# A change to a kernel

A Trainium2 kernel in Tile. Each change is traced through the code before it is run; then its result is given, and at the end why.

## The inputs

From the reference program:

~~~python
D_MODEL = 1024
BATCH = 1
SEQ = 1024
DEPTH = 1
ATTN_HEADS = 4
HEAD_DIM = 64
V_HEAD_DIM = 2 * HEAD_DIM
ATTN_WIDTH = ATTN_HEADS * V_HEAD_DIM
QK_WIDTH = ATTN_HEADS * 2 * HEAD_DIM
ROT_DIM = HEAD_DIM // 4
ROPE_THETA = 500000.0
Q_BLOCK = 128
LAMBDA_INIT_SCALE = 0.1
SSM_WIDTH = D_MODEL // 2
SSM_GROUP = 16
SSM_GROUPS = SSM_WIDTH // SSM_GROUP
SSM_STATE = 64
DT_MIN = 1e-3
DT_MAX = 1e-1
EPS = 1e-6
IN_SIZES = (QK_WIDTH, QK_WIDTH, ATTN_WIDTH, ATTN_WIDTH, SSM_WIDTH, SSM_WIDTH, D_MODEL, D_MODEL)
IN_WIDTH = sum(IN_SIZES)
IN_OFFSETS = tuple(int(o) for o in np.cumsum(IN_SIZES)[:-1])
kernel_name = "hybrid_diffattn_s5_encoder_block"
~~~

The reference program's inputs, by name, type and shape:

~~~text
x: float32 [1, 1024, 1024]
c: float32 [1, 1024]
positions: int32 [1, 1024]
w_ada: float32 [1, 1024, 3072]
b_ada: float32 [1, 3072]
g_pre: float32 [1, 1024]
w_in: float32 [1, 1024, 5120]
lam_qk: float32 [1, 4, 64]
g_subln: float32 [1, 128]
ssm_lam_re: float32 [1, 2, 32, 64]
ssm_lam_im: float32 [1, 2, 32, 64]
ssm_log_dt: float32 [1, 2, 32]
ssm_b_re: float32 [1, 2, 32, 64, 16]
ssm_b_im: float32 [1, 2, 32, 64, 16]
ssm_c_re: float32 [1, 2, 32, 16, 64]
ssm_c_im: float32 [1, 2, 32, 16, 64]
ssm_d: float32 [1, 512]
w_glu: float32 [1, 512, 512]
b_glu: float32 [1, 512]
w_up_attn: float32 [1, 512, 1024]
w_up_ssm: float32 [1, 512, 1024]
w_out: float32 [1, 1024, 1024]
g_final: float32 [1024]
~~~

## The kernel

This version passes the check below. Parts that the changes do not touch are left out, as marked.

~~~python
import math
from collections import deque
from contextlib import ExitStack
import concourse.bass as bass
import concourse.tile as tile
from concourse import mybir
from concourse._compat import with_exitstack
F32 = mybir.dt.float32
F32R = mybir.dt.float32r
I32 = mybir.dt.int32
AF = mybir.ActivationFunctionType
ALU = mybir.AluOpType
# ... lines 13 to 15 left out
P = 128
D = 1024
S = 1024
KD = D // P
T = 8
# ... lines 21 to 62 left out
):
    nc = tc.nc
    V, A, G, PE, SP = nc.vector, nc.scalar, nc.gpsimd, nc.tensor, nc.sync
# ... lines 66 to 71 left out
    def sub(o, a, b, e=None):
        tt(o, a, b, ALU.subtract, e)
    def ts(o, a, s1, s2, op0, op1=None, e=None):
        if op1 is None:
            (e or V).tensor_scalar(out=o, in0=a, scalar1=s1, scalar2=None, op0=op0)
        else:
            (e or V).tensor_scalar(out=o, in0=a, scalar1=s1, scalar2=s2, op0=op0, op1=op1)
    def stt(o, a, s, b, op0, op1):
        V.scalar_tensor_tensor(out=o, in0=a, scalar=s, in1=b, op0=op0, op1=op1)
    def act(o, i, f, **kw):
        A.activation(out=o, in_=i, func=f, **kw)
    def f32(ap):
        return ap.bitcast(F32)
    def split(hi, lo, src, lo_eng=None):
        act(hi, src, AF.Copy)
        sub(lo, src, f32(hi), lo_eng)
    pp = ctx.enter_context(tc.tile_pool(name="pp", bufs=1, side="left"))
    ps_mm = ctx.enter_context(tc.tile_pool(name="ps_mm", bufs=2, space=PSUM, side="left"))
    dr = ctx.enter_context(tc.tile_pool(name="dr", bufs=1, space=DRAM))
    cst = pp.tile([P, C_W], F32, name="cst")
    ident = cst[:, C_ID:C_ID + P]
    ones = pp.tile([P, 1], F32, name="ones")
    cols = pp.tile([P, 48], F32, name="cols")
    lamc = pp.tile([P, 1], F32, name="lamc")
    silc = pp.tile([P, KD], F32, name="silc")
    CC, CG, CB, CBG, CSUB = 0, 8, 16, 40, 44
    ud = dr.tile([512, S], F32, name="ud")
    yd = dr.tile([512, S], F32, name="yd")
    kd = dr.tile([8, P, 240], F32, name="kd")
    zsd = dr.tile([4, P, S], F32, name="zsd")
    gsd = dr.tile([8, P, S], F32, name="gsd")
    pad = dr.tile([8, P, S], F32, name="pad")
    ofd = dr.tile([4, P, S], F32, name="ofd")
    gad = dr.tile([8, P, S], F32, name="gad")
    zad = dr.tile([4, P, S], F32, name="zad")
    gd = dr.tile([1, D], F32, name="gd")
    w0 = w_in[0]
    OQ, OK, OV, OZA, OU, OZS, OGA, OGS = 0, 512, 1024, 1536, 2048, 2560, 3072, 4096
    GA1 = 4
    YF, YA, YB, YC, YL = 12.0, 2.75, 4.8, 3.2, 3.0
    NPE = (3, 4, 2, 1, 0, 0, 0, 1)
    WN = 16
    plan = []
    for b in range(4):
        plan.append((w0, OU + b * P, 8))
    for b in range(4):
        plan.append((w0, OZS + b * P, 8))
    for b in range(4):
        plan.append((w0, OZA + b * P, 8))
    for m in range(8):
        plan.append((w0, OGS + m * P, 8))
    for m in range(GA1):
        plan.append((w0, OGA + m * P, 8))
    for n in range(2):
        plan.append((w_glu[0], n * 2 * P, 4))
    for m in range(4):
        plan.append((w_up_ssm[0], m * 2 * P, 4))
    for o in (OQ, OK, OV):
        plan.append((w0, o, 8))
    for h in range(1, 4):
        for o in (OQ, OK, OV):
            plan.append((w0, o + h * P, 8))
    for m in range(GA1, 8):
        plan.append((w0, OGA + m * P, 8))
    for m in range(4):
        plan.append((w_up_attn[0], m * 2 * P, 4))
    w_state = {"load": 0, "split": 0, "get": 0, "eng": V}
    w_raw, w_hl = {}, {}
    def w_load(t=None):
        i = w_state["load"]
        if i >= len(plan):
            return
        src, c0, k = plan[i]
        n = 8 * P // k
        if t is None:
            t = pp.tile([P, 8 * P], F32, tag="wr", bufs=2, name="wr")
        SP.dma_start(out=t[:].rearrange("p (k n) -> p k n", k=k), in_=src[:, c0:c0 + n].rearrange("(k p) n -> p k n", p=P))
        w_raw[i] = t
        w_state["load"] += 1
    def w_split():
        i = w_state["split"]
        if i >= len(plan):
            return
# ... lines 155 to 161 stand in the diff
    def w_get(c0=None):
        i = w_state["get"]
        assert c0 is None or plan[i][1] == c0, (i, plan[i][1], c0)
        while w_state["load"] <= i:
            w_load()
        while w_state["split"] <= i:
            w_split()
        w_state["get"] += 1
        return w_hl.pop(i)
    def w_ahead():
        i = w_state["get"]
        while w_state["split"] <= min(i, len(plan) - 1):
            while w_state["load"] <= w_state["split"]:
                w_load()
            w_split()
        while w_state["load"] <= min(i + 1, len(plan) - 1):
            w_load()
    def unit(c0, K, rh, rl, evac, pool=None, w=None, off=0, ahead=(0, 0)):
        wh, wl = w or w_get(c0)
        for hf in range(2):
            ps = (pool or ps_mm).tile([P, 512], F32, tag="mm", name="mm")
            sl = slice(hf * 512, hf * 512 + 512)
            n = 0
            for k in range(K):
                for a, r in ((wh, rh), (wh, rl), (wl, rh)):
                    PE.matmul(out=ps, lhsT=a[:, k, off:off + P], rhs=r[:, k, sl], start=(n == 0), stop=(n == 3 * K - 1))
                    n += 1
                if (hf, k) == ahead:
                    w_ahead()
                yield 0.66
            evac(hf, sl, ps)
    def unit_pair(c0, rh, rl, evacs, pool=None, ahead=(0, 0)):
        w = w_get(c0)
        for b in range(2):
            yield from unit(c0, 4, rh, rl, evacs[b], pool, w, b * P, None if b else ahead)
    def run_all(g):
        for _ in g:
            pass
    def drive(main, fill):
        budget = 0.0
        for q in main:
            budget += q or 0.1
            while budget > 0:
                w = next(fill, None)
                if w is None:
                    budget = 0.0
                else:
                    budget -= w
    def chain(*gs):
        for g in gs:
            yield from g
    def rr_merge(*gs):
        gs = list(gs)
        while gs:
            for g in list(gs):
                if next(g, gs) is gs:
                    gs.remove(g)
                else:
                    yield 0.1
    def rsqrt_gen(pool, ss, n, scale, tg, res):
        v = pool.tile([P, n], F32, tag=tg + "v", name="rqv")
        i = pool.tile([P, n], I32, tag=tg + "i", name="nri")
        y = pool.tile([P, n], F32, tag=tg + "y", name="nry")
        t = pool.tile([P, n], F32, tag=tg + "t", name="nrt")
        res.append(y)
        ts(v, ss, scale, EPS, ALU.mult, ALU.add)
        yield
        ts(i, v[:].bitcast(I32), 1, None, ALU.logical_shift_right)
        yield
        ts(y[:].bitcast(I32), i, -1.0, float(0x5F3759DF), ALU.mult, ALU.add)
        yield
        for _ in range(3):
            mul(t, y, y)
            yield
            stt(t, t, -0.5, v, ALU.mult, ALU.mult)
            yield
            stt(y, t, 1.5, y, ALU.add, ALU.mult)
            yield
    def exp_precise(pool, dst, src, n, tg="ex"):
        xc = pool.tile([P, n], F32, tag=tg + "0", name="ex0")
# ... lines 242 to 308 left out
    def cmul(o_r, o_i, ar, ai, br, bi, t, e=None):
# ... lines 310 to 312 left out
        sub(o_r, o_r, t, e)
        mul(t, ai, br, e)
        add(o_i, o_i, t, e)
    def limit(g, n):
        for _ in range(n):
            if next(g, g) is g:
# ... lines 319 to 322 left out
    def startup():
# ... lines 324 to 326 left out
        xq = tc.alloc_tile_pool(name="xq", bufs=1, side="right")
# ... lines 328 to 343 left out
        def load_x(t):
            xt.append(xq.tile([P, D], F32, tag="x", bufs=T, name="x"))
            SP.dma_start(out=xt[t], in_=xv[t])
        def load_wa(k):
# ... lines 348 to 350 left out
            for a in range(2):
                SP.dma_start(out=w[:, :, a], in_=wav[:, :, a * D + k * P:a * D + k * P + P])
        SP.dma_start(out=cst, in_=cst_in)
# ... lines 354 to 374 left out
        for q in range(4):
            G.dma_start(out=dd[32 * q:32 * q + 32], in_=dv[q].partition_broadcast(32))
        G.dma_start(out=lq, in_=lam_qk[0].partition_broadcast(P))
# ... lines 378 to 388 left out
        def params_copy():
            pr_["pr"] = pr = sm("pr", 3)
            V.tensor_copy(out=pr, in_=pr_.pop("ps")[:, 0:96].rearrange("p (a g) -> p a g", a=3))
# ... lines 392 to 412 left out
        def csq(o_r, o_i, i_r, i_i, t):
# ... lines 414 to 417 left out
            sub(o_r, o_r, t)
            yield
        def grow(tab, n, m, t):
# ... lines 421 to 428 left out
            sub(o_r, o_r, t[0][:, 0:n])
            add(o_i, o_i, t[1][:, 0:n])
            yield
        def seed(tab, m):
            G.memset(tab[:, 0, 0], 1.0)
            G.memset(tab[:, 1, 0], 0.0)
# ... lines 435 to 438 left out
        def params_b():
            mag, sn, co, lr, li, den = (small[k] for k in ("mag", "sn", "co", "lr", "li", "den"))
            are, aim = sb("are"), sb("aim")
# ... lines 442 to 445 left out
            def coef():
# ... lines 447 to 455 left out
                sub(ci, ci, t1)
# ... lines 457 to 474 left out
            def e_pow():
                cur = (co, sn)
                t0 = sb("et0")
                for q in range(8):
# ... lines 479 to 481 left out
                    if q >= 2:
                        es.append(nxt)
                    if q == 1:
                        half.append(nxt)
# ... lines 486 to 507 left out
            def f_gen():
# ... lines 509 to 515 left out
                sub(fi, fi, t1)
# ... lines 517 to 521 left out
            mul(dd, dd, bc(cst[:, C_EYE:C_EYE + 16], 1, [P, 8, 16]), G)
            yield
        def put_tabs():
# ... lines 525 to 527 left out
            act(wt[0:64], small["wn"][0:64], AF.Copy)
            act(wt[64:P], small["wn"][64:P, :, ::-1, :], AF.Copy)
            yield 4.0
            for dst, nm in ((rb, "rbn"), (ra, "ran")):
                src = small[nm]
                act(dst[:, 0], src[:, 0], AF.Copy)
                act(dst[0:64, 1], src[0:64, 1], AF.Copy)
                act(dst[64:P, 1], src[64:P, 1], AF.Copy, scale=-1.0)
                yield 0.1
            tabs.update(wt=wt, rb=rb, ra=ra)
        def lam_gen():
# ... lines 539 to 547 left out
            sub(lamc, le[:, 1:2], le[:, 0:1])
# ... lines 549 to 553 left out
        def params_c():
# ... lines 555 to 557 left out
            for i, (bsrc, csrc) in enumerate(((b_re, c_re), (b_im, c_im))):
                SP.dma_start(out=bn[i], in_=bsrc[0].rearrange("d g p h -> g d (p h)"))
                for d in range(2):
                    SP.dma_start(out=cn[i][:, :, d, :], in_=csrc[0, d].rearrange("(t g) h p -> (g h) t p", t=4))
# ... lines 562 to 564 left out
            G.memset(bz, 0.0)
            yield 4.0
            for i in range(2):
# ... lines 568 to 571 left out
                act(bs[:, i], ps[:].rearrange("p (h g) -> p h g", h=16), AF.Copy)
# ... lines 573 to 576 left out
                act(bc_[:, i, :, :, 1], ps[:].rearrange("p (g h) -> p g h", h=16), AF.Copy)
# ... lines 578 to 580 left out
        def params_d():
# ... lines 582 to 592 left out
            for i in range(2):
                for d in range(2):
                    act(bz[64 * d:64 * d + 64, i, :, d, :], bb[64 * d:64 * d + 64, i].rearrange("p h g -> p g h"), AF.Copy,
# ... lines 596 to 621 left out
        def h_sc(k):
            ps = hps.pop(k)
# ... lines 624 to 658 left out
        def turn(t, k4):
# ... lines 660 to 667 left out
        def ev(t, k4, e):
            o, i = xnT[:, k4 * 4:k4 * 4 + 4, t * P:t * P + P], pss.pop((t, k4))[:].rearrange("p (k j) -> p k j", k=4)
            if e is V:
                V.tensor_copy(out=o, in_=i)
            else:
                act(o, i, AF.Copy)
# ... lines 674 to 677 left out
        def w_hi(i):
            wu[i] = [w_tile(i, "h")]
            act(wu[i][0], w_raw[i], AF.Copy)
        def w_lo(i):
            wu[i].append(w_tile(i, "l"))
            sub(wu[i][1], w_raw.pop(i), f32(wu[i][0]))
            if i < 3:
                w_state["split"] = w_state["get"] = max(i + 1, w_state["get"])
            else:
                w_hl[i] = tuple(t[:].rearrange("p (k n) -> p k n", k=8) for t in wu[i])
                w_state["split"] = i + 1
        hid = {}
        def h_hi(k, hf):
# ... lines 691 to 693 left out
            s, sl = hsc[k], slice(hf * 512, hf * 512 + 512)
# ... lines 695 to 699 left out
        def h_full(k):
            s = hsc.pop(k)
            act(xnT[:, k, :], xnT[:, k, :], AF.Identity, scale=s[:, 1:2], bias=s[:, 0:1])
        def h_lo(k):
            sub(hid["hl"][:, k, :], xnT[:, k, :], f32(hid["hh"][:, k, :]))
# ... lines 705 to 730 left out
        RG = [slice(0, 2), slice(2, 4), slice(4, 6), slice(6, 8)]
        ENG = {"V": V, "A": A}
        steps = {
            "q": sq, "i": silu_c, "a": lambda g: rs_act(RG[g]), "v": lambda g: run_all(rs_vec(RG[g])), "s": scale, "t": turn,
# ... lines 735 to 739 left out
        for s in START.split():
# ... lines 741 to 745 left out
        def u_evac(b):
            t = pp.tile([P, S], F32, tag="stg", bufs=2, name="uT")
            def f(hf, sl, ps):
                tv = t[:].rearrange("p (t j) -> p t j", t=T)[:, 4 - 4 * hf:8 - 4 * hf]
                act(tv[:, ::-1], ps[:].rearrange("p (t j) -> p t j", t=4), AF.Copy)
                if hf == 1:
                    SP.dma_start(out=ud[b * P:b * P + P, :], in_=t)
            return f
        for b in range(3):
            ev = u_evac(b)
            for hf in range(2):
                ev(hf, slice(hf * 512, hf * 512 + 512), upd[b, hf])
        st.release()
        def rest():
            w_state["eng"] = V
            sp2.append(tc.alloc_tile_pool(name="sp2", bufs=1, side="right"))
            s2p.append(tc.alloc_tile_pool(name="s2", bufs=1, side="right"))
            pc = params_c()
            yield next(pc)
# ... lines 765 to 770 left out
    def side_angles(rq):
        pi = rq.tile([P, T], I32, name="pi")
        pf = rq.tile([P, T], F32, name="pf")
        SP.dma_start(out=pi, in_=positions[0].rearrange("(j t) -> j t", t=T))
# ... lines 775 to 783 left out
    def ssm_main(t, ye):
# ... lines 785 to 789 left out
        def outer(o_r, o_i, br, bi, wr, wi, tmp):
            mul(o_r, br, wr)
            mul(tmp, bi, wi)
            sub(o_r, o_r, tmp)
# ... lines 794 to 796 left out
        def stage_a(i):
            g = slice(4 * i, 4 * i + 4)
# ... lines 799 to 806 left out
        def stage_rot(i):
            g = slice(4 * i, 4 * i + 4)
# ... lines 809 to 815 left out
        def stage_r(i):
# ... lines 817 to 819 left out
            act(rt, bc(r8[:, 4 * i:4 * i + 4], 2, [P, 4, P]), AF.Copy)
            G.memset(rt[0:64, :, 0:1], 0.0)
            G.memset(rt[64:P, :, P - 1:P], 0.0)
            for q in range(2):
                f = rr[:, q].rearrange("p g a b -> p g (a b)")
                act(f[:, :, 0:64][:, :, ::-1], f[:, :, 64:P], AF.Copy, scale=1.0 - 2.0 * q)
            d["rt"] = rt
        def stage_u(i):
            ut = hb.tile([P, 4, P], F32, tag="ut", bufs=2, name="ut")
            for q in range(4):
                r0 = (4 * i + q) * 16
                SP.dma_start(out=ut[:, q, :], in_=ud[r0:r0 + 16, :].rearrange("h (t j) -> t h j", t=T))
            st_[i]["ut"] = ut
        def stage_b(i):
# ... lines 834 to 836 left out
            for q in range(2):
# ... lines 838 to 840 left out
                act(gt[:, q], ps[:].rearrange("p (c q) -> p c q", c=4), AF.Copy)
            d.update(gt=gt)
        def stage_k(i):
# ... lines 844 to 853 left out
            act(kf[:, P:240], kp[:, 16:P], AF.Copy)
# ... lines 855 to 857 left out
            SP.dma_start(out=kd[i], in_=kf)
            m = hb.tile([P, 4, P], F32, tag="m", bufs=2, name="m")
            for c4 in range(4):
                src = kd[i, 32 * c4:32 * c4 + 16, :]
                SP.dma_start(out=m[:, c4, :], in_=toeplitz(src))
# ... lines 863 to 869 left out
        def stage_c(i):
# ... lines 871 to 885 left out
            sub(wv[:, 1], wv[:, 1], t1)
# ... lines 887 to 902 left out
        def stage_d(i):
            d = st_.pop(i)
# ... lines 905 to 912 left out
            sub(z[:, 1], z[:, 1], t1)
            return d, z
        def stage_e(i, d, z):
# ... lines 916 to 923 left out
            act(ys, yp, AF.Copy if i < NH - 1 else AF.Gelu_apprx_tanh)
            for c4 in range(4):
                r0 = (4 * i + c4) * 16
                SP.dma_start(out=yd[r0:r0 + 16, :].rearrange("h (t j) -> t h j", t=T), in_=ys[:, c4, :])
        NH = 8
        w_state["eng"] = V
        ang = side_angles(yep)
        next(ang)
# ... lines 932 to 945 left out
        for i in range(NH):
# ... lines 947 to 957 left out
            if prev is not None:
                stage_e(*prev)
            if i in (3, 5, 7):
                SP.dma_start(out=ye[:, (i - 3) // 2], in_=yd[(i - 3) // 2 * P:(i - 1) // 2 * P, :])
# ... lines 962 to 977 left out
    def side_evac(dst, m, func):
        t = pp.tile([P, S], F32, tag="stg", bufs=2, name="side")
        scale = 0.5 if func == AF.Tanh else 1.0
        def f(hf, sl, ps):
            act(t[:, sl], ps, func, scale=scale)
            if hf == 1:
                SP.dma_start(out=dst[m], in_=t)
# ... lines 985 to 1000 left out
    def side_prep(rq, ps2):
        xs = rq.tile([P, 2, T, 2, 64], F32, name="xs")
        G.memset(xs[:, 0], 1.0)
        G.memset(xs[:, 1], 0.0)
        wg = {}
        def load_wg(kk):
            if kk < KD:
                wg[kk] = rq.tile([P, D], F32, tag="wg", bufs=4, name="wg")
                SP.dma_start(out=wg[kk], in_=w_ada[0, kk * P:kk * P + P, 2 * D:3 * D])
        bg = rq.tile([1, D], F32, name="bg")
        SP.dma_start(out=bg, in_=b_ada[0, 2 * D:3 * D].unsqueeze(0))
# ... lines 1012 to 1033 left out
        for kk in range(KD):
            w = wg.pop(kk)
# ... lines 1036 to 1046 left out
        for hf in range(2):
            ps = ps2.tile([1, 512], F32, tag="tp", bufs=2, name="gp")
            PE.matmul(out=ps, lhsT=ones, rhs=acc[:, hf * 512:hf * 512 + 512], start=True, stop=True)
            act(gr[:, hf * 512:hf * 512 + 512], ps, AF.Copy, scale=0.5)
            yield
        SP.dma_start(out=gd, in_=gr)
    SB, SC = 4, 4
    def s2_main():
# ... lines 1055 to 1059 left out
        def load_g(m):
            if m < 8:
                gts[m] = yp.tile([P, S], F32, tag="gt", bufs=3, name="gt")
                SP.dma_start(out=gts[m], in_=gsd[m])
        yq = tc.alloc_tile_pool(name="yq", bufs=1, side="right")
        yh = yq.tile([P, 4, S], F32R, name="yh")
        yl = yq.tile([P, 4, S], F32R, name="yl")
        zts = {}
        def load_z(n):
            if n < 4:
                zts[n] = yq.tile([P, S], F32, tag="zt", bufs=2, name="zt")
                SP.dma_start(out=zts[n], in_=zsd[n])
        co = yp.tile([P, T * 8], F32, name="cos")
        sn = yp.tile([P, T * 8], F32, name="sin")
        yp.tile([P, 120], F32, name="pad")
        G.tensor_copy(out=co, in_=rt["co"])
        G.tensor_copy(out=sn, in_=rt["sn"])
        rt.update(co=co, sn=sn)
        t = yq.tile([P, S], F32, name="yt")
        for r in range(2):
            SP.dma_start(out=t[64 * r:64 * r + 64], in_=yd[3 * P + 64 * r:3 * P + 64 * r + 64, :])
        yield 2.0
        for b in range(3):
            split(yh[:, b], yl[:, b], ye[:, b])
            yield 1.5
        load_z(0)
        load_z(1)
        act(t[0:64], t[0:64], AF.Gelu_apprx_tanh)
        split(yh[:, 3], yl[:, 3], t)
        yield 1000.0
        def glu_ev(n):
            def ev(hf, sl, ps):
                zt = zts[n]
                sg = yq.tile([P, 512], F32, tag="sg", bufs=2, name="sg")
                mul(zt[:, sl], zt[:, sl], (ye[:, n] if n < 3 else t)[:, sl])
                act(sg, ps, AF.Sigmoid, bias=cols[:, CBG + n:CBG + n + 1])
                mul(sg, sg, zt[:, sl])
                split(y2h[:, n, sl], y2l[:, n, sl], sg)
                if hf == 1:
                    load_z(n + 2)
            return ev
        for n in range(0, 4, 2):
            for q in unit_pair(n * P, yh, yl, [glu_ev(n), glu_ev(n + 1)]):
                yield q
            if n == 0:
                for m in range(3):
                    load_g(m)
        yq.release()
        yep.release()
        p2 = tc.alloc_tile_pool(name="p2", bufs=1, side="left")
        cosT = p2.tile([P, S], F32, name="cosT")
        sinT = p2.tile([P, S], F32, name="sinT")
        rt.update(p2=p2, cosT=cosT, sinT=sinT)
        yg = tc.alloc_tile_pool(name="yg", bufs=1, side="right")
        prep = side_prep(yg, ps2)
        pts = {}
        def up_ev(m):
            def ev(hf, sl, ps):
                gt = gts[m]
                if hf == 0:
                    pts[m] = yg.tile([P, S], F32, tag="pt", bufs=2, name="pt")
                stt(pts[m][:, sl], gt[:, sl], 1.0, ps, ALU.add, ALU.mult)
                if hf == 1:
                    A.dma_start(out=pad[m], in_=pts[m])
                    load_g(m + 3)
            return ev
        for m in range(0, 8, 2):
            for q in unit_pair(m * P, y2h, y2l, [up_ev(m), up_ev(m + 1)], ahead=(1, 0)):
                next(prep, None)
                yield q
        run_all(prep)
        yg.release()
        yp.release()
        ps2.release()
    drive(s2_main(), s1_fill)
    p2, cosT, sinT = rt["p2"], rt["cosT"], rt["sinT"]
    po = tc.alloc_tile_pool(name="po", bufs=1, side="right")
    p3 = tc.alloc_tile_pool(name="p3", bufs=1, side="right")
    ps3 = tc.alloc_tile_pool(name="ps_3", bufs=1, space=PSUM, side="right")
    heads = {}
    pend = deque()
    def pop():
        if pend:
            pend.popleft()()
    def flush():
        while pend:
# ... lines 1146 to 1151 stand in the diff
                pop()
            yield q
    def rope_unit(c0, scale, h, finish):
        t = {}
        def ev(hf, sl, ps):
            if hf == 0:
                t["q"] = p3.tile([P, S], F32R, tag="ta", bufs=2, name="rq")
            tq = t["q"]
            lo = tq
            q = f32(tq[:, sl])
            e = V if h == 0 else G
            act(q, ps, AF.Copy, scale=scale)
            def turn():
                sh = p3.tile([P, 512], F32, tag="tb", name="rs")
                V.stream_shuffle(out=sh, in_=q, mask=ROPE_SWAP)
                mul(sh, sh, sinT[:, sl], e)
                mul(q, q, cosT[:, sl], e)
                add(q, q, sh, e)
            def cut():
                if hf == 0:
                    t["h"] = p3.tile([P, S], F32R, tag="tc", name="rh")
                hi = t["h"]
                act(hi[:, sl], q, AF.Copy)
# ... lines 1175 to 1183 stand in the diff
        heads.setdefault(h, {})["qq"] = qq
        def finish(hi, lo, sl):
            for cc in range(2):
                for r, t in enumerate((hi, lo)):
                    SP.dma_start(out=f32(qq[64 * r:64 * r + 64, cc, sl]), in_=f32(t[64 * cc:64 * cc + 64, sl]))
            heads[h]["q_done"] = True
            if h == 0 and sl.start == 0:
                turn_q(0)
        yield from rope_unit(OQ + h * P, 0.125, h, finish)
    def prep_k(h):
        kk = p3.tile([P, 2, S], F32R, tag="kk", bufs=2, name="kk")
        heads[h].update(kk=kk)
        def finish(hi, lo, sl):
            for cc in range(2):
                for r, t in enumerate((hi, lo)):
                    SP.dma_start(out=f32(kk[64 * r:64 * r + 64, cc, sl]), in_=f32(t[64 * cc:64 * cc + 64, sl]))
        yield from rope_unit(OK + h * P, 1.0, h, finish)
    qb_t = {}
    def turn_q(p):
        h, q = divmod(p, 4)
        if h > 3:
            return
        qq = heads[h]["qq"]
        assert heads[h].get("q_done")
        qb_t[p] = qb = p3.tile([P, 2, 256], F32R, tag="qb", bufs=2, name="qb")
        tok = slice(q * 256, q * 256 + 256)
        for r in range(2):
            SP.dma_start(out=f32(qb[64 * r:64 * r + 64]), in_=f32(qq[64 - 64 * r:P - 64 * r, :, tok]))
    def prep_v(h):
        vt = p3.tile([P, S], F32, tag="tv", name="vt")
        heads[h]["vt"] = vt
        def ev(hf, sl, ps):
            act(vt[:, sl], ps, AF.Copy)
        yield from unit(OV + h * P, 8, hh, hl, ev)
    def make_v(h):
        vt = heads[h].pop("vt")
        vh = p3.tile([P, 8, P], F32R, tag="vh", name="vh")
        vl = p3.tile([P, 8, P], F32R, tag="vl", name="vl")
        for hf in range(2):
            ps = ps3.tile([P, 4, P], F32, tag="tp", bufs=2, name="tp")
            for k in range(4):
                PE.transpose(ps[:, k, :], vt[:, (hf * 4 + k) * P:(hf * 4 + k + 1) * P], ident)
            split(vh[:, hf * 4:hf * 4 + 4], vl[:, hf * 4:hf * 4 + 4], ps)
        heads[h].update(vh=vh, vl=vl)
    def load_za(h):
        heads[h]["of"] = pp.tile([P, S], F32, tag="stg", bufs=2, name="of")
        SP.dma_start(out=heads[h]["of"], in_=zad[h])
    def s3_fill():
        for h in range(1, 4):
            yield from prep_q(h)
            yield from prep_k(h)
            yield from prep_v(h)
        yield from lazy_units([(OGA + m * P, gad, m, AF.Tanh) for m in range(GA1, 8)])
    e_t, wt_t = {}, {}
    def qk(g):
# ... lines 1239 to 1245 stand in the diff
        tb = slice(i % 2 * P, i % 2 * P + P)
        nm = po.tile([P, 2], F32, tag="nm", bufs=2, name="nm")
        zz = po.tile([P, 2], F32, tag="zz", bufs=2, name="zz")
        es = []
        for cc in range(2):
            sc = ps3.tile([P, S], F32, tag="sc", bufs=2, name="sc")
            for hf in range(2):
                sl = slice(hf * 512, hf * 512 + 512)
                PE.matmul(out=sc[:, sl], lhsT=H["qq"][:, cc, tok], rhs=H["kk"][:, cc, sl], start=True, stop=False)
                PE.matmul(out=sc[:, sl], lhsT=qb_t[g // 2][:, cc, tb], rhs=H["kk"][:, cc, sl], start=False, stop=True)
            V.tensor_reduce(out=nm[:, cc:cc + 1], in_=sc, axis=AX.X, op=ALU.max, negate=True)
            e = p3.tile([P, S], F32, tag="e", bufs=4, name="e")
            act(e, sc, AF.Exp, bias=nm[:, cc:cc + 1], accum_out=zz[:, cc:cc + 1])
            es.append(e)
        e_t[g] = (es, zz)
        if g % 2 == 0:
            turn_q(g // 2 + 1)
    def mix(g):
        h, i = divmod(g, 8)
        es, zz = e_t[g]
        r = heads[h]["zr"][:, i]
        w = po.tile([P, 1], F32, tag="wm", bufs=2, name="wm")
        V.reciprocal(out=r, in_=zz)
        stt(w, r[:, 1:2], zz[:, 0:1], lamc, ALU.mult, ALU.mult)
        stt(es[0], es[1], w[:, 0:1], es[0], ALU.mult, ALU.add)
        e_t[g] = es[0]
    def transpose_w(g):
        p, s = divmod(g, 2)
        if s == 0:
            wt_t[p] = (p3.tile([P, 8, 256], F32R, tag="wth", name="wth"),
                       p3.tile([P, 8, 256], F32R, tag="wtl", name="wtl"))
        wh, wl = wt_t[p]
        e = e_t.pop(g)
        for hf in range(2):
            ps = ps3.tile([P, 4, P], F32, tag="tp", bufs=2, name="tp")
            for k in range(4):
                kt = hf * 4 + k
                PE.transpose(ps[:, k, :], e[:, kt * P:kt * P + P], ident)
            split(wh[:, hf * 4:hf * 4 + 4, s * P:s * P + P], wl[:, hf * 4:hf * 4 + 4, s * P:s * P + P], ps)
    def pv(p):
        h, q = divmod(p, 4)
        H = heads[h]
        wh, wl = wt_t.pop(p)
        ps = ps3.tile([P, 512], F32, tag="tp", bufs=2, name="pv")
        n = 0
        for kt in range(8):
            for a, r in ((H["vh"], wh), (H["vh"], wl), (H["vl"], wh)):
                PE.matmul(out=ps[:, 0:256], lhsT=a[:, kt, :], rhs=r[:, kt, :], start=(n == 0), stop=(n == 23))
                n += 1
        act(H["o"][:, q * 256:q * 256 + 256], ps[:, 0:256], AF.Copy)
    def o_turn(h):
        H = heads[h]
        o = H["o"]
        H["on"] = on = o[:].rearrange("p (t e) -> p t e", t=8)
        for hf in range(2):
            ps = ps3.tile([P, 4, P], F32, tag="tp", bufs=2, name="tp")
            for k in range(4):
                PE.transpose(ps[:, k, :], o[:, (hf * 4 + k) * P:(hf * 4 + k + 1) * P], ident)
            act(on[:, hf * 4:hf * 4 + 4], ps, AF.Copy)
    def o_norm(h, e=G, big=None):
# ... lines 1306 to 1312 stand in the diff
                jk = p3.tile([P, 512], F32, tag="tb", name="sq")
            else:
# ... lines 1315 to 1322 stand in the diff
        res = []
        for n, _ in enumerate(rsqrt_gen(po, ss, 8, 1.0 / P, "o", res)):
            if n % 3 == 2:
                yield
        rs = res[0]
        mul(rs, rs, zr[:, :, 0])
        mul(on, on, bc(rs[:], 2, [P, 8, P]), e)
        yield
    def o_back(h):
        H = heads.pop(h)
        on, of = H["on"], H["of"]
        pss = []
        for hf in range(2):
            ps = ps3.tile([P, 512], F32, tag="tp", bufs=2, name="tp")
            for k in range(4):
                PE.transpose(ps[:, k * P:k * P + P], on[:, hf * 4 + k, :], ident)
            pss.append(ps)
        for hf, ps in enumerate(pss):
            sl = slice(hf * 512, hf * 512 + 512)
            stt(of[:, sl], ps, cols[:, CSUB:CSUB + 1], of[:, sl], ALU.mult, ALU.mult)
        return of
    def s3_main():
        run_all(with_pend(chain(prep_q(0), prep_k(0), prep_v(0)), 1))
        flush()
        make_v(0)
# ... lines 1348 to 1369 stand in the diff
            fa += FD * (1 - 2 * odd)
            if g < NG:
                qk(g)
            if 1 <= g <= NG:
                mix(g - 1)
            if g >= 3 and odd:
                pv((g - 3) // 2)
            spot(0, g)
            yield fa / 2
            spot(1, g)
            yield fa / 2
            if 1 <= g <= NG:
                transpose_w(g - 1)
# ... lines 1383 to 1391 stand in the diff
    op = tc.alloc_tile_pool(name="op", bufs=1, side="right")
    oh = op.tile([P, 4, S], F32R, name="oh")
    ol = op.tile([P, 4, S], F32R, name="ol")
    sgs, pts = {}, {}
    def load_m(m):
        if m < 8:
            sgs[m] = op.tile([P, S], F32, tag="sg", bufs=3, name="sga")
            SP.dma_start(out=sgs[m], in_=gad[m])
            pts[m] = op.tile([P, S], F32, tag="pt", bufs=3, name="pta")
            SP.dma_start(out=pts[m], in_=pad[m])
    def s3_tail():
        o_turn(3)
        load_za(3)
        norm = o_norm(3, V, op.tile([P, S], F32, tag="pt", bufs=3, name="sq2"))
        next(norm)
        ofl = []
# ... lines 1408 to 1413 stand in the diff
        for h in range(3):
            split(oh[:, h], ol[:, h], ofl[h])
            yield 3.0
        of = o_back(3)
        split(oh[:, 3], ol[:, 3], of)
        yield 1000.0
    drive(s3_tail(), fill3)
    ps3.release()
    hpq[1].release()
    hpq[0].release()
    mp = tc.alloc_tile_pool(name="mp", bufs=1, side="left")
    ps4 = tc.alloc_tile_pool(name="ps_4", bufs=1, space=PSUM, side="right")
    mh = mp.tile([P, 8, S], F32R, name="mh")
    ml = mp.tile([P, 8, S], F32R, name="ml")
    wq = tc.alloc_tile_pool(name="wq", bufs=1, side="left")
    class Pool4:
        @staticmethod
        def tile(*a, **k):
            k["tag"] = "m4"
            return ps4.tile(*a, bufs=6, **k)
    wv = w_out[0].rearrange("(k p) n -> p k n", p=P)
    ov = out[0].rearrange("(j t) d -> t j d", t=T)
    xv = x[0].rearrange("(j t) d -> t j d", t=T)
    wo = []
    def load_wo(hf, pool):
        woh = pool.tile([P, 8, 512], F32R, name="woh")
        wol = pool.tile([P, 8, 512], F32R, name="wol")
        wo.append((woh, wol))
        raws = {}
        def load(j):
            if j < 4:
                raws[j] = wq.tile([P, 8 * P], F32, tag="wor", bufs=2, name="wor")
                SP.dma_start(out=raws[j][:].rearrange("p (k n) -> p k n", k=2),
                             in_=wv[:, 2 * j:2 * j + 2, hf * 512:hf * 512 + 512])
        load(0)
        load(1)
        for j in range(4):
            yield
            split(woh[:, 2 * j:2 * j + 2].rearrange("p k n -> p (k n)"),
                  wol[:, 2 * j:2 * j + 2].rearrange("p k n -> p (k n)"), raws[j])
            load(j + 2)
    wgen = load_wo(0, wq)
    late = []
    def merge_late():
        if late:
            m, sl = late.pop(0)
            split(mh[:, m, sl], ml[:, m, sl], pts[m][:, sl])
            if sl.start > 0:
                load_m(m + 3)
    def merge_ev(m):
        def ev(hf, sl, ps):
            sg, pt = sgs[m], pts[m]
            stt(sg[:, sl], sg[:, sl], 1.0, ps, ALU.add, ALU.mult)
            add(pt[:, sl], pt[:, sl], sg[:, sl], G if m < 7 else V)
            merge_late()
            late.append((m, sl))
        return ev
    for m in range(3):
        load_m(m)
    w_state["eng"] = V
    for m in range(0, 8, 2):
        for n, _ in enumerate(unit_pair(m * P, oh, ol, [merge_ev(m), merge_ev(m + 1)], Pool4)):
            if m == 0 and n == 12 or m in (2, 4) and n in (2, 10):
                next(wgen, None)
    merge_late()
    run_all(wgen)
    op.release()
    po.release()
    fp = tc.alloc_tile_pool(name="fp", bufs=1, side="right")
    xr = []
    for t in range(T):
        a = fp.tile([P, D], F32, tag="xr", bufs=T, name="xr")
        SP.dma_start(out=a, in_=xv[t])
        xr.append(a)
        if t == 0:
            gate = pp.tile([P, D], F32, tag="wh", bufs=2, name="gate")
            SP.dma_start(out=gate, in_=gd[0].partition_broadcast(P))
            wgen = load_wo(1, fp)
            next(wgen)
    gf = pp.tile([P, D], F32, tag="wl", bufs=2, name="gf")
    SP.dma_start(out=gf, in_=g_final.partition_broadcast(P))
# ... lines 1495 to 1508 left out
    def cut(t, hf, lo, n):
        ps = Pool4.tile([P, 512], F32, name="op")
        woh, wol = wo[hf]
        tok = slice(t * P, t * P + P)
        i = 0
        for k in range(8):
            for a, r in ((mh, woh), (mh, wol), (ml, woh)):
                PE.matmul(out=ps[:, 0:n], lhsT=a[:, k, tok], rhs=r[:, k, lo:lo + n], start=(i == 0), stop=(i == 23))
                i += 1
        return ps[:, 0:n]
# ... lines 1519 to 1529 left out
    def finish(t, rs):
        stt(xr[t], xr[t], rs, gf, ALU.mult, ALU.mult)
        SP.dma_start(out=ov[t], in_=xr[t])
    for t in range(T):
        part(t, slice(0, 512), cut(t, 0, 0, 512), 0)
        next(wgen, None)
        ts(cc[:, t:t + 1], sq[:, t, 0:1], 1.0 / D, EPS, ALU.mult, ALU.add)
    for t in range(T - 1):
        part(t, slice(512, D), cut(t, 1, 0, 512), 1)
        rs = inv(t, 1)
        if t < T - 2:
            finish(t, rs)
    t = T - 1
    mul(xg[:, 0:512], xr[t][:, 0:512], gf[:, 0:512], G)
    part(t, slice(512, 768), cut(t, 1, 0, 256), 1)
    finish(T - 2, rs)
    part(t, slice(768, D), cut(t, 1, 256, 256), 2,
# ... lines 1547 to 1549 left out
    act(xg[:, 0:512], xg[:, 0:512], AF.Copy, scale=rs)
    SP.dma_start(out=ov[t][:, 0:512], in_=xg[:, 0:512])
# ... lines 1552 to 1568 left out
def kernel(**inputs):
# ... lines 1570 to 1577 left out
    for name, a in named:
        arrays[f"in_{name}_dram"] = a
        args.append(nc.dram_tensor(f"in_{name}_dram", a.shape, _mybir.dt.from_np(a.dtype), kind="ExternalInput").ap())
    args.append(nc.dram_tensor("out_0_dram", (1, S, D), F32, kind="ExternalOutput").ap())
# ... lines 1582 to 1586 left out
~~~

## The check

Each version is built for the chip and then run in the instruction-level simulator with its race detector on. The run must end, and the outputs must be finite and agree with the reference within bounds. A version can fail by a data race, a semaphore race, a deadlock, NaN or inf, wrong values, a read of memory that it has not written, or a refusal by the build. The simulator fills memory that was never written with NaN and refuses most reads of bytes that still belong to an earlier tile. Tile gives a tile its slot at its first write; tiles of one tag take their slots in the order in which the code first writes them, while other ready work may be reordered; a deadlock over slots is found when the kernel is built.

## Change 1, to the kernel above

~~~diff
--- before.py
+++ after.py
@@ -155,7 +155,12 @@
         r = w_raw.pop(i)
         h = pp.tile([P, 8 * P], F32R, tag="wh", bufs=2, name="wh")
         l = pp.tile([P, 8 * P], F32R, tag="wl", bufs=2, name="wl")
-        split(h, l, r, w_state["eng"])
+        act(h, r, AF.Copy)
+        if w_state["eng"] is G:
+            for j in range(0, 8 * P, 512):
+                sub(l[:, j:j + 512], r[:, j:j + 512], f32(h[:, j:j + 512]), G)
+        else:
+            sub(l, r, f32(h))
         k = plan[i][2]
         w_hl[i] = tuple(t[:].rearrange("p (k n) -> p k n", k=k) for t in (h, l))
         w_state["split"] += 1
@@ -1146,6 +1151,15 @@
             pop()
     def skip():
         pass
+    def pop_turn():
+        while pend:
+            kind, fn = pend.popleft()
+            fn()
+            if kind == "turn":
+                break
+    def pop_cut():
+        if pend and pend[0][0] == "cut":
+            pend.popleft()[1]()
     def with_pend(g, every):
         for n, q in enumerate(g):
             if q is not None and n % every == 0:
@@ -1175,9 +1189,11 @@
                 sub(lo[:, sl], q, f32(hi[:, sl]), e)
                 if h == 0:
                     finish(hi, lo, sl)
-            pend.extend([turn, skip, skip, cut])
-            if hf == 1 and h > 0:
-                pend.append(lambda: finish(t["h"], lo, slice(0, S)))
+            def cut_all():
+                cut()
+                if hf == 1:
+                    finish(t["h"], lo, slice(0, S))
+            pend.extend([turn, skip, skip, cut] if h == 0 else [("turn", turn), ("cut", cut_all)])
         yield from unit(c0, 8, hh, hl, ev)
     def prep_q(h):
         qq = p3.tile([P, 2, S], F32R, tag="qq", bufs=2, name="qq")
@@ -1239,7 +1255,8 @@
         h, i = divmod(g, 8)
         H = heads[h]
         if i == 0:
-            flush()
+            while pend:
+                pop_turn()
             H["o"] = po.tile([P, S], F32, tag="o", bufs=2, name="o")
             H["zr"] = po.tile([P, 8, 2], F32, tag="zr", bufs=2, name="zr")
         tok = slice(i * P, i * P + P)
@@ -1306,7 +1323,6 @@
         H = heads[h]
         on, zr, o = H["on"], H["zr"], H["o"]
         ss = po.tile([P, 8], F32, tag="oss", name="oss")
-        z2 = po.tile([P, 8], F32, tag="wm", bufs=2, name="z2")
         for hf in range(2):
             sl = slice(hf * 512, hf * 512 + 512)
             if big is None:
@@ -1315,8 +1331,12 @@
                 jk = big[:, sl]
             act(jk, o[:, sl], AF.Square)
             yield
+            if hf == 1:
+                z2 = po.tile([P, 8], F32, tag="wm", bufs=2, name="z2")
             V.tensor_reduce(out=ss[:, 4 * hf:4 * hf + 4], in_=jk.rearrange("p (t e) -> p t e", t=4) if big is not None
                             else jk[:].rearrange("p (t e) -> p t e", t=4), axis=AX.X, op=ALU.add)
+            if hf == 0:
+                yield
         mul(z2, zr[:, :, 0], zr[:, :, 0])
         mul(ss, ss, z2)
         yield
@@ -1348,22 +1368,26 @@
         w_state["eng"] = G
         NG = 32
         gens = {}
+        STEPS = ((3, 2), (4, 0), (4, 2), (5, 0), (5, 1), (6, 0), (6, 1), (7, 0), (7, 1))
         def spot(s, g):
             h, i = divmod(g, 8)
-            if g < 8:
+            if 1 <= h < 4 and (i, s) in STEPS:
+                next(gens[h], None)
+            if s == 0:
+                pop_turn()
+            if s == 2 and i >= 5:
+                pop_cut()
+            if (i, s) == (0, 0) and h >= 2:
+                SP.dma_start(out=ofd[h - 2], in_=o_back(h - 2))
+            if not 1 <= h < 4:
                 return
-            if (i, s) == (2, 0) and h < 4:
+            if (i, s) == (2, 0):
                 make_v(h)
-            if (i, s) == (2, 1) and h < 4:
+            if (i, s) == (3, 1):
                 o_turn(h - 1)
                 gens[h] = o_norm(h - 1)
-            elif h in gens and next(gens[h], gens) is gens:
-                gens.pop(h)
-            if (i, s) == (5, 0):
+            if (i, s) == (7, 0):
                 load_za(h - 1)
-            if (i, s) == (6, 0):
-                assert h not in gens
-                SP.dma_start(out=ofd[h - 1], in_=o_back(h - 1))
         for g in range(NG + 2):
             fa, fb = (FA, FB) if g < 24 else (LA, LB)
             odd = g % 2
@@ -1383,9 +1407,9 @@
             yield fb / 2
             spot(2, g)
             yield fb / 2
-    FA, FB, FD = 3.1, 1.0, 1.0
+    FA, FB, FD = 3.2, 1.0, 1.0
     LA, LB = 2.45, 1.0
-    fill3 = with_pend(s3_fill(), 2)
+    fill3 = s3_fill()
     drive(s3_main(), fill3)
     p3.release()
     p2.release()
@@ -1408,6 +1432,7 @@
         for h in range(3):
             ofl.append(op.tile([P, S], F32, tag="sg", bufs=3, name="ofl"))
             SP.dma_start(out=ofl[h], in_=ofd[h])
+        next(norm)
         next(norm)
         yield 3.0
         run_all(norm)
~~~

### Trace

1. The diff, hunk by hunk.
 - `w_split`: `split` is inlined. If the engine is G, the subtraction goes in two 512-column pieces into `l` (tag `wl`).
 - New `pop_turn` and `pop_cut`, which expect `(kind, fn)` tuples in `pend`.
 - `rope_unit`: for h > 0 it queues tuples and puts `finish` inside `cut_all`; for h = 0 the list is as before.
 - `qk`: `flush()` becomes `while pend: pop_turn()`.
 - `o_norm`: `z2` (tag `wm`) is requested later, and one more yield follows the first reduce.
 - `spot`: the timetable `STEPS`; `o_turn` moves to (3,1), `load_za` to (7,0), `o_back` to (0,0) of the next head.
 - FA is 3.2; `fill3` loses `with_pend`; the tail has one more `next(norm)`.

2. `w_split`. `act(h, r, AF.Copy)` writes all of `h`, then pieces j = 0 and 512 cover columns 0–1023 of `l`, exactly 8*P. The operands are SBUF slices, legal for GpSimd, and `f32(hi[:, sl])` is already a form in use. With V, `sub(l, r, f32(h))` passes e=None; the printed assignments of `w_state["eng"]` give V or G, and the definition of `tt` is left out. Nothing goes unwritten.

3. Can a bare function meet `kind, fn = pend.popleft()`? Head 0 queues `[turn, skip, skip, cut]` and runs inside `run_all(with_pend(...,1))`, then `flush()` empties the queue before the loop over g starts. `s3_fill` covers heads 1 to 3 only, so from then on every entry is a tuple. Conversely, `pop()` is called only by `with_pend` and `flush`, both finished by then. The types never mix.

4. Is each head ready in time? A unit costs 16 × 0.66 = 10.56, and a head 31.68. Even g gives 4.2 + 1.0 = 5.2 and odd g 2.2 + 1.0 = 3.2, so two g make 8.4 and eight make 33.6. An evacuation runs at the next() after its last matmul yield.
 - Head 1: q half 0 passes 5.28 in g=1; the turn comes at g=2. q half 1 passes 10.56 in g=2; g=3 pops cut, turn. k half 0 passes 15.84 in g=3; g=4 pops `cut_all` of q, then the turn of k. k half 1 passes 21.12 in g=4; g=5 spot 0 pops cut, turn, and spot 2 (i=5) pops the last `cut_all`. v ends past 31.68 in g=7.
 - Head 2 begins 1.92 ahead: q half 1 passes 42.24 in g=10, `cut_all` of q comes at g=12, and k is finished at g=13.
 - Head 3: `cut_all` of q at g=19. k half 1 passes 84.48 in g=20, its turn is at g=21 and its `cut_all` at g=21 spot 2.

5. `turn_q` asserts `q_done`. It first needs head h at g = 8h−2, that is 6, 14, 22; `q_done` is set at g = 4, 12, 19. `qk(8h)` reads `H["kk"]`, finished at 5, 13, 21. `make_v(h)` at 8h+2 finds `vt` evacuated. After g=21 nothing is queued, so dropping `with_pend` from `fill3` strands no closure.

6. Slots of the rope tags. `tc` has one buffer: the q unit's `t["h"]` is last read by its `finish`, which precedes the k unit's first cut in the queue. `ta` has two: only q and k of a head are live, and the next head's q tile is first written at or after g=8, 16, past both finishes. No slot is requested ahead of its owner's last read.

7. Tag `tb`, one buffer, is shared by the shuffle tile `rs` and the square tile `sq`. Could a turn be traced between a square and its reduce? At (3,2) `act(jk...)` writes half 0; at (4,0) `next(gens[h])` runs the reduce and stops at the new yield, and only after that does `pop_turn` run. At (4,2) half 1 is squared; at (5,0) the reduce again precedes `pop_turn`. `pop_cut` uses no `tb`. Every owner is closed before the following one is written.

8. Count of `o_norm` steps: square, reduce, square, reduce with muls make four. `rsqrt_gen` yields 3 + 9 = 12 times, and n = 2, 5, 8, 11 give four more. The ninth resumes the loop to its end, multiplies `on` and yields. `STEPS` has nine entries, (3,2) to (7,1), and `gens[h]` is made at (3,1). So `on` is normalised before `o_back(h-2)` at (0,0) one head later. `z2` is written by `mul(z2, ...)` and read by the next mul, under the new name position, so its slot in `wm` is short-lived.

9. Lifetimes moved by the later `o_back`. Tag `o` has two buffers: `o(h)` is first written by `pv(4h)` at g = 8h+3, whereas `o(h-2)` is last read by `o_back` at g = 8h. `zr(h)` is first written by `mix` at 8h+1, and `zr(h-2)` is last read at 8(h−1)+7. `o_turn(h-1)` at 8h+3 spot 1 follows the last `pv` of that head at 8h+1. `o_back(2)` falls at g=32, inside `range(34)`, before the tail reads `ofd`. Its `of` is loaded at g=31; the other `stg` slot lets `lazy_units` tiles pass through, each ending with its own DMA.

10. PSUM: `o_back` takes two `tp` tiles, writes both and then reads them; `tp` has two buffers and earlier ones are evacuated in code before it. Bank collisions, which the Trainium skill's PSUM page says the hardware does not arbitrate, are kept off because Tile orders same-bank accesses by two engines and gives live tiles separate banks.

11. Tail: the nexts are square 0 into `big`, then reduce 0 and square 1 through the two calls, then `run_all`. The `pt` tile is read by both reduces before `load_m` can reuse the slot. Head 3's `of` comes from `load_za(3)` as before.

12. Weighing: no tag grows, no name is read unset, and the asserts hold with two or more g in hand. The riskiest new access is the sharing of `tb` between squares and turns, closed by `next(gens[h], None)` standing ahead of `pop_turn()` in `spot`. The forecast is a pass; the remaining doubt lies in the scheduler's slot handling.

Verdict before the run: it passes the check (chance of passing: 86 in 100).

### Result

The version passed the check. It also gave the right result on a Trainium2 chip.

## Why change 1 passed

A near version deadlocked:

~~~text
DeadlockException: Deadlock detected!
Tile rs_5136 (needed by I-5137, InstStreamShuffle from kernel.py::1180) is waiting for a slot of tag 'tb' of pool 'p3' (bufs=1); all of that tag's slots are held by sq_5100.
If the tiles on a line above must be live at the same time, raise bufs= for their tag or give some of them another tag.
  line 1603, in kernel: with _tile.TileContext(nc) as tc:
~~~

From that version to this one:

~~~diff
--- before.py
+++ after.py
@@ -1324,5 +1324,4 @@
         on, zr, o = H["on"], H["zr"], H["o"]
         ss = po.tile([P, 8], F32, tag="oss", name="oss")
-        z2 = po.tile([P, 8], F32, tag="wm", bufs=2, name="z2")
         for hf in range(2):
             sl = slice(hf * 512, hf * 512 + 512)
@@ -1333,6 +1332,10 @@
             act(jk, o[:, sl], AF.Square)
             yield
+            if hf == 1:
+                z2 = po.tile([P, 8], F32, tag="wm", bufs=2, name="z2")
             V.tensor_reduce(out=ss[:, 4 * hf:4 * hf + 4], in_=jk.rearrange("p (t e) -> p t e", t=4) if big is not None
                             else jk[:].rearrange("p (t e) -> p t e", t=4), axis=AX.X, op=ALU.add)
+            if hf == 0:
+                yield
         mul(z2, zr[:, :, 0], zr[:, :, 0])
         mul(ss, ss, z2)
@@ -1366,7 +1369,9 @@
         NG = 32
         gens = {}
-        STEPS = ((3, 2), (4, 0), (5, 0), (5, 1), (6, 0), (6, 1), (7, 0), (7, 1))
+        STEPS = ((3, 2), (4, 0), (4, 2), (5, 0), (5, 1), (6, 0), (6, 1), (7, 0), (7, 1))
         def spot(s, g):
             h, i = divmod(g, 8)
+            if 1 <= h < 4 and (i, s) in STEPS:
+                next(gens[h], None)
             if s == 0:
                 pop_turn()
@@ -1382,6 +1387,4 @@
                 o_turn(h - 1)
                 gens[h] = o_norm(h - 1)
-            if (i, s) in STEPS:
-                next(gens[h], None)
             if (i, s) == (7, 0):
                 load_za(h - 1)
@@ -1430,4 +1433,5 @@
             ofl.append(op.tile([P, S], F32, tag="sg", bufs=3, name="ofl"))
             SP.dma_start(out=ofl[h], in_=ofd[h])
+        next(norm)
         next(norm)
         yield 3.0
~~~

The easiest place to break is tag `tb` of pool `p3`, with one buffer, shared by `rs` in `turn` and `sq` in `o_norm`. A square tile is released only after its `V.tensor_reduce`. If a turn is written in between, its `V.stream_shuffle` wants the slot while the releasing reduce stands later in the code.

The near version did that. It squared half 0 at (3,2), and at (4,0) ran `pop_turn()` before `next(gens[h], None)`. That next then reduced half 0 and squared half 1 in one step, so the second square stayed open across `pop_turn()` at (5,0). By the budget, turns are popped at both g=12 and g=13. The message says `rs_5136` waits for `tb`, held by `sq_5100`; which half `sq_5100` is, it does not say.

Here the next stands ahead of `pop_turn()`, and the added `if hf == 0: yield` ends the (4,0) step after the reduce. Half 1 is squared at (4,2) and reduced at (5,0), again before the turn. The rule, that a one-buffer tag needs its owner's last read before the next owner's write in the code where that read cannot overtake the waiting write, comes from the message and the code; that the reduce cannot overtake the waiting shuffle here is likely, not named.

The trace in hindsight. Step 7 decided it: it asked whether a turn could fall between a square and its reduce, and closed it at both (4,0) and (5,0) by the order of `next(gens[h], None)` and `pop_turn` and by the new yield. The recount agrees: 33.6 per eight g against 31.68 per head, `q_done` at g = 4, 12, 19 against needs at 6, 14, 22, and nine steps in `STEPS` for nine resumptions. Step 9 rests partly on the left-out body of `lazy_units`, and step 2 on the left-out `tt`. The pass settles the slot doubt of step 12 for this build.

To carry over. When generator steps are interleaved with queued closures that share a one-buffer tag, list what each resumption writes and reads up to its yield, and check that no closure writing that tag is popped between a tile's write and its last read.
